# A change to a kernel

A Trainium2 kernel in raw Bass. Each change is traced through the code before it is run; then its result is given, and at the end why.

## The inputs

From the reference program:

~~~python
D_MODEL = 1024
BATCH = 1
SEQ = 256
DEPTH = 2
CHUNK = 64
GLA_HEADS = 4
GLA_DK = 64
GLA_DV = 128
GLA_RANK = 16
GLA_TAU = 16.0
RET_HEADS = 4
RET_DK = 128
RET_DV = 128
ROPE_BASE = 10000.0
D_FF = 2816
N_EXPERTS = 8
TOP_K = 2
D_FF_EXPERT = 1408
EPS = 1e-6
GLA_QK = GLA_HEADS * GLA_DK
GLA_V = GLA_HEADS * GLA_DV
RET_QK = RET_HEADS * RET_DK
RET_V = RET_HEADS * RET_DV
MIX_WIDTH = GLA_V + RET_V
IN_SPLITS = (GLA_QK, GLA_QK, GLA_V, GLA_V, GLA_RANK, RET_QK, RET_QK, RET_V, RET_V)
IN_WIDTH = sum(IN_SPLITS)
N_DENSE = (DEPTH + 1) // 2
N_MOE = DEPTH // 2
F32 = jnp.float32
CTX_LEN = 256
GRID_W = 64
MLA_HEADS = 8
QK_NOPE_DIM = 64
QK_ROPE_DIM = 32
QK_HEAD_DIM = QK_NOPE_DIM + QK_ROPE_DIM
V_HEAD_DIM = 64
Q_LORA_RANK = 256
KV_LORA_RANK = 128
MLA_OUT = MLA_HEADS * V_HEAD_DIM
CONV_DIM = 512
CONV_K = 3
D_IN = Q_LORA_RANK + KV_LORA_RANK + QK_ROPE_DIM + 3 * CONV_DIM
KV_COL_START = Q_LORA_RANK
KV_COL_END = Q_LORA_RANK + KV_LORA_RANK + QK_ROPE_DIM
N_MOD = 9
def setup_inputs(seed=0):
    out = dict(first_inputs(seed))
    for name, value in second_inputs(seed + 1).items():
        if name != "x":
            out[name + "_2"] = value
    return out
def setup_inputs(seed=0):
    import zlib
    import numpy as np
    out = dict(_drawn_inputs(seed))
    spreads = {}
    factors = {'norm_mix_g': 3.209,
     'norm_ffn_g': 2.944,
     'gla_b_alpha': 4.683,
     'gla_norm_g': 8.0,
     'ret_gn_g': 4.386,
     'ret_gn_b': 4.281,
     'ctx_2': 3.833,
     'b_ada_2': 3.21,
     'q_norm_w_2': 8.0,
     'kv_norm_w_2': 8.0}
    for name, (base, spread) in spreads.items():
        noise = np.random.default_rng([zlib.crc32(name.encode()), seed]).standard_normal(out[name].shape)
        drawn = base * np.exp(spread * noise) if base else spread * noise
        out[name] = __import__('jax').numpy.asarray(drawn.astype(out[name].dtype))
    for name, factor in factors.items():
        out[name] = (out[name] * factor).astype(out[name].dtype)
    return out
~~~

## The kernel

This version passes the check below. Parts that the changes do not touch are left out, as marked.

~~~python
import math
from contextlib import ExitStack
import numpy as np
import concourse.bass as bass
from concourse import mybir
F32 = mybir.dt.float32
F32R = mybir.dt.float32r
I32 = mybir.dt.int32
U32 = mybir.dt.uint32
ALU = mybir.AluOpType
ACT = mybir.ActivationFunctionType
AX = mybir.AxisListType
P = 128
D = 1024
KT = D // P
SEQ = 256
# ... lines 17 to 27 left out
GT = FFN_GROUP // P
D_FF = 2816
EXPERTS = 8
# ... lines 31 to 40 left out
MOE = "ffn1.1"
# ... lines 42 to 112 left out
def program(nc, a, out):
    ctx = ExitStack()
    with ctx:
# ... lines 116 to 125 left out
        X, _ = at("residual", 4096, [P, KT, 512])
# ... lines 127 to 129 left out
        RAW, _ = at("weights_raw", 3 * 2816, [P, 3, 2816])
        WS, ws_at = at("weights_split", 6 * FFN_GROUP, [P, 3, 2, FFN_GROUP], F32R)
        AH, ah_at = at("ada_halves", 3 * 1024, [P, 2, 4, 3 * P])
        AROW, _ = at("ada_rows", 384, [P, 3 * P])
        TAB, _ = at("tables", TABLE_W, [P, TABLE_W])
        MX, mx_at = at("mix_extra", 2048, [P, 2048])
        SUMS = [[at(f"ada_sums{i}{s}", 384, [P, 3 * P], F32, mx_at + 768 * i + 384 * s)[0] for s in range(2)] for i in range(2)]
        COLS, _ = at("vector_columns", PACKS * P, [P, PACKS * P])
        MOD1, _ = at("mod_first", 96, [P, 96])
        MOD2, _ = at("mod_second", 288, [P, 144, 2])
        COND1, _ = at("cond_first", 8, [P, KT])
        COND2, _ = at("cond_second", 16, [P, KT, 2])
        TRIG, trig_at = at("trig", 512, [P, 2, SEQ])
        CONDP1, _ = at("cond_first_padded", KT * 32, [P, KT, 32], F32, g_at + 2 * GT * 512 - 256)
        CONDP2, _ = at("cond_second_padded", KT * 32, [P, KT, 32], F32, trig_at)
        RS, _ = at("rstd", 512, [P, 512])
        AB, _ = at("norm_scale", 16, [P, KT, 2])
        HG, _ = at("half_gate", 16, [P, KT, 2])
        WAL, _ = at("w_alpha", 512, [16, DEPTH, 256])
        ROUT, _ = at("router_w", 64, [P, KT, EXPERTS])
        SMALL, _ = at("small", 96, [P, 96])
        IDX, _ = at("expert_index", 16, [P, 2, EXPERTS], U32)
        RANK_EXPERT, _ = at("rank_expert", EXPERTS, [P, EXPERTS], I32)
        BLOCKS, _ = at("block_tables", EXPERTS + MOE_BLOCKS, [P, EXPERTS + MOE_BLOCKS])
        PACK, _ = at("vector_rows", 512, [P, PACKS, P], F32, mx_at)
        AF = [at(f"ada_first{i}", KT * D, [P, KT, D], F32, w)[0] for i, w in enumerate((hn_at, g_at))]
        TOKX, _ = at("token_rows", 2048, [P, 2, D], F32, g_at + KT * D)
        TOKC, _ = at("context_rows", 2048, [P, 2, D], F32, g_at + 4096)
        ROWF = [at(f"first_rows{i}", 512, [P, 512], F32, w)[0] for i, w in enumerate((trig_at, mx_at + 1280))]
        POSI, _ = at("positions", 256, [1, SEQ], I32, mx_at + 512)
        POSF, _ = at("positions_float", 256, [1, SEQ], F32, mx_at + 768)
        ANG, _ = at("angles", 768, [P, 3, SEQ], F32, mx_at + 1024)
        QT, _ = at("gla_q", 512, [P, 2, SEQ], F32, g_at)
        KG, _ = at("gla_k", 512, [P, 2, SEQ], F32, g_at + 512)
        VG, _ = at("gla_v", 1024, [P, 2, 512], F32, g_at + 1024)
        RG_G, _ = at("gla_gate", 1024, [P, 4, SEQ], F32, g_at + 2048)
        RQ, _ = at("ret_q", 1024, [P, 4, SEQ], F32, g_at + 3072)
        RK, _ = at("ret_k", 1024, [P, 4, SEQ], F32, g_at + 4096)
        RV, _ = at("ret_v", 1024, [P, 2, 512], F32, g_at + 5120)
        RG_R, _ = at("ret_gate", 1024, [P, 4, SEQ], F32, g_at + 6144)
        GA, _ = at("gla_rank", 256, [16, SEQ], F32, g_at + 7168)
        GD, _ = at("gla_decay", 3584, [P, 7, 512], F32, g_at + 7424)
        QF, _ = at("gla_products", 2048, [P, 4, 512], F32, hn_at + 2048)
        KD, _ = at("gla_key_decayed", 1024, [P, 2, 512], F32, hn_at + 6144)
        SG, _ = at("gla_state", 768, [P, 3, 2, P], F32, hn_at + 7168)
        SC, _ = at("gla_scores", 1024, [P, 8, P], F32, mx_at)
        KR, _ = at("ret_key_rows", 1024, [P, 2, 4, P], F32, mx_at + 1024)
        QD, _ = at("ret_q_decayed", 1024, [P, 4, SEQ], F32, g_at)
        SR, _ = at("ret_scores", 1024, [P, 2, 4, P], F32, g_at + 6144)
        OG, _ = at("gla_out", 1024, [P, 4, SEQ], F32, g_at + 8448)
        OR, _ = at("ret_out", 1024, [P, 4, SEQ], F32, g_at + 9472)
        SR2 = [at(f"ret_state{i}", 512, [P, 4, P], F32, g_at + w)[0] for i, w in enumerate((2048, 2560, 10496))]
        MIXG, _ = at("gla_split", 2048, [P, 2, 4, SEQ], F32R, g_at)
        MIXR, _ = at("ret_split", 2048, [P, 2, 4, SEQ], F32R, g_at + 3072)
        SQO, _ = at("out_squares", 1024, [P, 1024], F32, ring_at)
        RTO, _ = at("out_rstd", 1024, [P, 8, P], F32, ring_at + 1024)
        HROW = [at(f"token_rows_split{i}", 2048, [P, 2, D], F32R, hn_at + 2048 + 4096 * i)[0] for i in range(2)]
        XB = [at(f"block_split{i}", 2048, [P, 2, KT, P], F32R, hn_at + 4096 * i)[0] for i in range(2)]
        W2R, _ = at("expert_down", W2_PAIRS * 2 * D, [P, W2_PAIRS, 2, D], F32, g_at)
        HID, _ = at("block_hidden", FFN_GROUP, [P, FFN_GROUP], F32, g_at + W2_PAIRS * 2 * D)
        HIDT, _ = at("block_hidden_turned", FFN_GROUP, [P, GT, P], F32, g_at + W2_PAIRS * 2 * D + FFN_GROUP)
        RTAB, _ = at("route_tables", 2 * P, [P, 2 * P], F32, trig_at + 256)
        YS, _ = at("block_out_split", 2048, [P, 2, D], F32R, ring_at)
        ROUTE, _ = at("routing", 512, [P, 512], F32, mx_at)
        GATES, _ = at("expert_gates", 768, [P, MOE_DENSE, SEQ], F32, mx_at + 512)
        GATE_DIAG, _ = at("gate_diagonals", 768, [P, MOE_DENSE, 2, P], F32, mx_at + 1280)
        PICK, _ = at("block_pick", 512, [P, 2, 2 * P], F32R, mx_at)
        SQUARES, _ = at("end_squares", 4096, [P, 2, KT, SEQ], F32, hn_at)
        END_DIAG, _ = at("end_diagonal", 256, [P, SEQ], F32, mx_at + 1280)
        PLACE = [at(f"block_place{i}", 256, [P, SEQ], F32R, mx_at + 512 + 256 * i)[0] for i in range(2)]
        SLOT_ROWS, _ = at("slot_rows", 512, [P, 2, SEQ], F32, mx_at + 1280)
        FIRST, _ = at("first_choice_place", 256, [P, SEQ], F32, mx_at + 1792)
# ... lines 202 to 204 left out
        CQ, _ = at("latents", 1536, [P, 3, 512], F32, g_at + 6160)
        CNQ, _ = at("q_latent_split", 2048, [P, 2, 2, 512], F32R, ring_at)
        CNK, _ = at("kv_latent_split", 1024, [P, 2, 512], F32R, g_at + 10240)
        KPE, _ = at("rope_key", 512, [QK, 512], F32, mx_at)
        CY, _ = at("conv_out", 1024, [P, 2, 512], F32, mx_at + 512)
        CV = [CY[:, 0, :], CY[:, 1, :], GC[0][:, :], GC[1][:, :]]
        RS2, _ = at("rstd_kv", 512, [P, 512], F32, mx_at + 1536)
        QH, _ = at("mla_q", 4096, [QK, 8, 512], F32, g_at)
        KH, _ = at("mla_k", 4096, [QK, 8, 512], F32, g_at + 4096)
        VH, _ = at("mla_v", 2048, [P, 4, 512], F32, g_at + 8192)
        PR, _ = at("mla_probs", 2048, [P, 4, 512], F32, ring_at)
        PT = [at(f"mla_probs_t{i}", 1024, [P, 2, 4, P], F32, w)[0] for i, w in enumerate((mx_at + 512, g_at + 10240))]
        DG, _ = at("mla_sum_diagonals", 512, [P, 4, P], F32, mx_at)
        XT, _ = at("final_rows", 2048, [P, 2, D], F32, g_at)
        XF, _ = at("final_columns", 2048, [P, KT, SEQ], F32, g_at + 2048)
        PS = [ctx.enter_context(nc.psum_tensor(f"bank{i}", [P, 512], F32)) for i in range(8)]
# ... lines 221 to 227 left out
        ada_half = [sem(f"ada_half{i}") for i in range(2)]
# ... lines 229 to 232 left out
        ada_used = sem("ada_used")
        ada_copied = sem("ada_copied")
        cond_padded = sem("cond_padded")
        ada_done = sem("ada_done")
# ... lines 237 to 242 left out
        mod_ready = sem("mod_ready")
# ... lines 244 to 283 left out
        S = stage
# ... lines 285 to 289 left out
        def load(w, c0, n, kts, cuts, k0=0):
# ... lines 291 to 313 left out
        for layer in range(DEPTH):
# ... lines 315 to 335 left out
        for layer in range(DEPTH):
# ... lines 337 to 355 left out
        for i, u in enumerate(units):
            last_unit[u[0]] = i
        def ffn_weights(name):
            i = int(name[-1])
            if name == "ffn1.0":
# ... lines 361 to 367 left out
        FFN = {"ffn1.0": (2, 256, 12), "ffn1.1": (EXPERTS, 256, 3), "ffna.0": (2, 512, 24), "ffnb.0": (2, 512, 12),
               "ffna.1": (2, 512, 24), "ffnb.1": (2, 256, 0)}
        ADA_TILES = 3
        ADA_COLS = ADA_TILES * P
# ... lines 372 to 390 stand in the diff
                return self.conds
            def chunk(self, g, c):
                return g * self.per + (self.chunks + c)
            def halves(self, g, c, h):
# ... lines 395 to 402 stand in the diff
            _tiles += x.n_turns * x.n
            _mods += x.n_turns
            _first += 0 if x.first_block else x.n_turns * x.n
# ... lines 406 to 418 left out
        def mod1(layer, chunk, k):
            return MOD1[:, layer * 48 + chunk * 8 + k:layer * 48 + chunk * 8 + k + 1]
# ... lines 421 to 425 left out
        def col(name, i=0, n=1, rows=P):
            return COLS[0:rows, COL[name] + i:COL[name] + i + n]
        ORDER = []
        for layer in range(DEPTH):
            ORDER += [f"in1.{layer}", f"out1.{layer}", f"ffn1.{layer}"]
        for layer in range(DEPTH):
            ORDER += [f"{n}.{layer}" for n in ("ffna", "in2", "uq", "ukv", "in3", "out2", "ffnb")]
        ends = {n: (PH[ORDER[i + 1]] if i + 1 < len(ORDER) else (len(units), len(blocks))) for i, n in enumerate(ORDER)}
        XU, _x = {}, 4
        for name in ORDER:
# ... lines 436 to 438 left out
            elif name in FFN:
                turns, T, _ = FFN[name]
                _x += turns * KT * (T // 256)
# ... lines 442 to 466 left out
        for name in ["start"] + ORDER:
            turns = FFN[name][0] if name in FFN and name != MOE else 1
# ... lines 469 to 493 left out
        def _(sp):
# ... lines 495 to 499 left out
            def load_block(n):
                w, c0, cols, kts, k0 = blocks[n]
# ... lines 502 to 514 left out
            def load_ffn(name):
                turns = FFN[name][0]
# ... lines 517 to 587 left out
            for n in range(4):
                c = n % 2 * 512
                sp.dma_start(AF[n // 2][:, :, c:c + 512], kcols(a["ada_w"][0], n * 512, 512)).then_inc(wide_full[n], 16)
# ... lines 591 to 594 left out
            sp.wait_ge(ada_done, 4)
# ... lines 596 to 613 left out
        def _(pe):
            mm = pe.matmul
            def passes(ps, w_parts, x_parts, first, last):
# ... lines 617 to 619 left out
                return mm(ps, wl, xh, start=False, stop=last)
# ... lines 621 to 638 left out
            def ada_half_rows(bank, condp, h):
                for j in range(4):
                    i = mm(PS[bank][32 * j:32 * j + 32, 0:ADA_COLS], condp[:, 4 * h + j, :], AH[:, h, j, :],
                           start=h == 0, stop=h == 1)
                i.then_inc(ada_used, 1)
            def ada_columns(place, rows, tiles, conds, bank=4):
                for t in range(tiles):
                    c = place + conds * t
                    i = mm(PS[bank][:, c:c + conds], rows[:, t * P:(t + 1) * P], tab("adapick")[:, 0:conds],
                           start=True, stop=True)
                i.then_inc(ada_done, 1)
            def first_modulation():
                for n in range(5):
                    if n < 4:
# ... lines 653 to 656 left out
                        for k in range(KT):
                            j = k % 4
                            i = mm(PS[(7, 0)[n % 2]][32 * j:32 * j + 32, :], CONDP1[:, k, :], AF[n // 2][:, k, c:c + 512],
                                   start=k < 4, stop=k >= 4)
                        i.then_inc(first_rows, 1)
# ... lines 662 to 675 stand in the diff
                n = norms[0]
                tiles = T // P
                pick = lambda t: tab("tokpick")[:, 7 - t:7 - t + tiles]
                pe.wait_ge(square_added, added + 6 * turns)
                for t in range(tiles):
                    mm(PS[6][:, 0:tiles], RS[:, t * P:(t + 1) * P], pick(t), start=t == 0, stop=False)
                for s in range(seg):
                    pe.wait_ge(square_ready, ready + 7 * turns + s + 1)
# ... lines 684 to 704 left out
            def ffn(name):
                turns, T, n_ada = FFN[name]
# ... lines 707 to 710 left out
                if name == "ffn1.0":
                    pe.wait_ge(cond_padded, 1)
                for g in range(turns):
                    for p in range(30):
# ... lines 715 to 729 left out
                        if n_ada:
                            ada_sums(g, ADA[name], p)
            def ada_sums(g, x, p):
                for c in range(x.per):
                    if p == x.sum_at[4 * c + 3] + 2:
                        if c == 0:
                            pe.wait_ge(mod_ready, g + x.mods)
                        pe.wait_ge(ada_used, x.halves(g, c, 1) + 2)
                        for t in range(ADA_TILES):
                            for s in range(x.conds_of(g, c)):
                                at_col = x.conds * (ADA_TILES * c + t) + s
                                i = mm(PS[4][:, at_col:at_col + 1], x.sums[c % 2][s][:, t * P:(t + 1) * P], tab("ones")[:, 0:1],
                                       start=True, stop=True)
                        i.then_inc(ada_done, 1)
            def experts():
                x, x0 = ADA[MOE], XU[MOE] + MOE_DENSE * KT
                def ada_rows(n, h):
                    pe.wait_ge(ada_half[h], 16 * (x.chunks + n + 1))
                    if h == 0:
                        pe.wait_ge(ada_copied, x.copied + n)
                    ada_half_rows(7, CONDP2, h)
                def ada_turned(n):
                    pe.wait_ge(ada_copied, x.copied + n + 1)
                    pe.wait_ge(mod_ready, x.mods + n)
                    ada_columns(0, AROW, ADA_TILES, 2, 6)
# ... lines 755 to 803 left out
                def turn(b):
                    for c, (c0, cn) in enumerate(UP_CHUNKS):
                        pe.wait_ge(S["moe_hidden"], 3 * b + c + 1)
                        if c == 0 and b == 0:
                            pe.wait_ge(mod_ready, x.mods + x.n_turns)
# ... lines 809 to 845 left out
                def dense(g):
                    dr, gh = DR[MOE], GH_AT[MOE]
                    n1, n2 = 1 + 2 * g, 2 + 2 * g
                    for p in range(30):
# ... lines 850 to 883 left out
                        if g == MOE_DENSE - 1 and p == 25:
                            pe.wait_ge(mod_ready, x.mods + n2 + 1)
# ... lines 886 to 919 left out
            def out1(name, layer):
# ... lines 921 to 927 left out
                        i.then_inc(unit_done, 1)
                pe.wait_ge(split_both, u0 + 2)
                for k in order:
# ... lines 931 to 946 stand in the diff
                for m in range(KT):
                    pe.wait_ge(x_updated, XU[name] + seg * (m - 1))
                    unit(u0 + m, (u0 + m) % 3, PS[2 + m % 2][:, 0:T], (hn(0, T), hn(1, T)))
# ... lines 950 to 965 left out
            for layer in range(DEPTH):
                T = SEQ
                norm("start" if layer == 0 else "ffn1.0", T)
# ... lines 969 to 983 left out
                def gla_scores():
                    pe.wait_ge(S["gla_products"], 5 * (layer + 1))
                    for kind, (bank, ki, qi) in enumerate(((2, 1, 0), (5, 3, 2))):
# ... lines 987 to 1009 left out
                def outputs(ready, place, scores, values, query, state, signal):
                    pe.wait_ge(*ready)
                    for h in range(HEADS):
                        for t in range(2):
                            b, c0 = PS[place(h)[0]], place(h)[1] + t * P
# ... lines 1015 to 1085 left out
                for i in range(29):
# ... lines 1087 to 1098 left out
                        unit_pair(u, slot, [PS[b][:, 0:T] for b in (0, 1)], (hn(0, T), hn(1, T)), wk)
                    elif i == 1:
                        pass
                    elif rows is not None:
# ... lines 1103 to 1119 stand in the diff
                norm(f"out1.{layer}", T)
                if layer == 0:
                    wait_h()
                    ffn("ffn1.0")
            def two_norms():
# ... lines 1125 to 1128 left out
                for j, (tile, c, ready) in enumerate(parts):
# ... lines 1130 to 1140 left out
            for layer in range(DEPTH):
# ... lines 1142 to 1152 left out
                def latent_sums():
                    pe.wait_ge(S["latent_squares"], 3 * (layer + 1))
                    parts = [(i, t, t) for t in range(Tq // P) for i in (0, 1)] + [(2, t, 4 + t) for t in range(4)]
                    for n, (i, t, c) in enumerate(parts):
# ... lines 1157 to 1235 left out
                pairs, done = att_pairs(layer), att_first(layer)
                first, per = 2 * done, len(pairs) // 4
# ... lines 1238 to 1283 left out
        def _(act):
# ... lines 1285 to 1289 left out
            def split(u, slot, raw, full, used):
# ... lines 1291 to 1295 left out
                act.activation(split_view(slot, 0, kts, n), raw, ACT.Copy).then_inc(split_high, 1)
# ... lines 1297 to 1344 left out
            def ffn(name):
                turns, T, n_ada = FFN[name]
                u0, n0 = PH[name]
                dr, gh = DR[name], GH_AT[name]
                last = name == "ffnb.1"
                ahead(u0 - 1, u0 + 2)
                table(ACT.Silu)
                def turn(g, more):
                    if n_ada:
                        ada_parts(g, ADA[name], 0)
                    for p in range(30):
# ... lines 1356 to 1362 left out
                        elif p < 2 * GT:
                            act.wait_ge(drained[1], g * GT + (dr[1] + f + 1))
                            act.activation(gs(0, T)[:, f, :], RING[:, 1, 0:T], ACT.Copy).then_inc(g_high, 1)
# ... lines 1366 to 1376 left out
            def ada_parts(g, x, p):
                for q, at_unit in enumerate(x.load_at):
                    c, h = q // 2, q % 2
                    if p == at_unit:
                        act.wait_ge(ada_used, x.halves(g, c, h))
                        act.dma_start(AH[:, h, :, :], x.view[g][c, h]).then_inc(ada_half[h], 16)
            def experts():
                x, x0 = ADA[MOE], XU[MOE] + MOE_DENSE * KT
                dr, gh = DR[MOE], GH_AT[MOE]
                def load_ada(n):
                    for h in range(2):
                        act.wait_ge(ada_used, x.halves(n, 0, h))
                        act.dma_start(AH[:, h, :, :], x.view[n][0, h]).then_inc(ada_half[h], 16)
                def copy_ada(n):
                    act.wait_ge(ada_used, x.halves(n, 0, 1) + 2)
                    act.wait_ge(ada_done, x.done(n, -1))
                    act.activation(AROW[:, :], PS[7][:, 0:ADA_COLS], ACT.Copy).then_inc(ada_copied, 1)
                    if n + 1 < x.n_turns:
                        load_ada(n + 1)
                def split_up(n):
# ... lines 1397 to 1399 left out
                    act.activation(up_split(n, 0), up_raw(n), ACT.Copy).then_inc(split_high, 1)
# ... lines 1401 to 1432 left out
                for g in range(MOE_DENSE):
                    for p in range(30):
# ... lines 1435 to 1443 left out
                        elif p < 2 * GT:
                            act.wait_ge(drained[1], g * GT + (dr[1] + f + 1))
                            act.activation(gs(0, SEQ)[:, f, :], RING[:, 1, 0:SEQ], ACT.Copy).then_inc(g_high, 1)
# ... lines 1447 to 1454 left out
                for b in range(MOE_BLOCKS):
# ... lines 1456 to 1460 left out
                    for c, (c0, cn) in enumerate(UP_CHUNKS):
                        act.activation(HID[:, c0:c0 + cn], PS[c][:, 0:cn], ACT.Silu).then_inc(S["moe_silu"], 1)
                    for c, (c0, cn) in enumerate(UP_CHUNKS):
                        act.wait_ge(S["moe_hidden_turned"], 3 * b + c + 1)
                        act.activation(HIDT[:, 4 * c:4 * c + cn // P, :].rearrange("p a b -> p (a b)"),
                                       PS[7 if c == 1 else 6][:, 0:cn], ACT.Copy).then_inc(S["moe_hidden_copied"], 1)
# ... lines 1467 to 1480 left out
                    for h in range(2):
                        act.wait_ge(*((S["moe_down"], GT * (b + 1)) if h else (S["moe_y_part"], b + 1)))
                        act.activation(YS[:, 0, h * 512:(h + 1) * 512], PS[4 + h][:, :], ACT.Copy,
                                       scale=SLOT_GATE[:, b % 4:b % 4 + 1]).then_inc(S["moe_y_high"], 1)
                table(ACT.Sqrt)
                for k in range(KT):
                    act.wait_ge(x_updated, x0 + KT * (MOE_BLOCKS - 1) + k + 1)
                    act.activation(SQUARES[:, 0, k, :], X[:, k, 0:SEQ], ACT.Square).then_inc(S["end_squares"], 1)
                    act.activation(SQUARES[:, 1, k, :], X[:, k, 0:SEQ], ACT.Square, scale=col("final_g", k))\
                        .then_inc(S["end_squares"], 1)
            def out_phase(name):
                u0, u1 = PH[name][0], ends[name][0]
                seg = SQ[name][2]
                for u in range(u0, u1):
                    ahead(u, u1 + (0 if name == "out1.1" else 2))
# ... lines 1496 to 1503 stand in the diff
            act.wait_ge(turned_out_cols, 1)
            act.activation(COND1[:, :], col("c", 0, KT), ACT.Silu).then_inc(S["cond_made"], 1)
            act.activation(COND2[:, :, 0], col("c_2", 0, KT), ACT.Silu).then_inc(S["cond_made"], 1)
            act.activation(COND2[:, :, 1], col("c_ctx_2", 0, KT), ACT.Silu).then_inc(S["cond_made"], 1)
            for layer in range(DEPTH):
# ... lines 1509 to 1517 left out
                if layer == 0:
                    for n in range(4):
                        act.wait_ge(first_rows, n + 1)
# ... lines 1521 to 1529 stand in the diff
                u0, _ = PH[name]
                dr = DR[name]
                def gate_log():
# ... lines 1533 to 1539 left out
                def gla_keys():
                    act.wait_ge(S["gla_keys_turned"], layer + 1)
                    act.activation(KD[:, 1, :], PS[7][:, :], ACT.Copy).then_inc(S["gla_keys_copied"], 1)
                def ret_keys():
                    act.wait_ge(S["ret_keys_turned"], layer + 1)
                    for t in range(2):
                        for h in range(HEADS):
                            act.activation(KR[:, t, h, :], PS[5 + t][:, h * P:(h + 1) * P], ACT.Copy,
                                           scale=tab("ret_key")[:, h:h + 1]).then_inc(S["ret_keys_copied"], 1)
                def ret_copy():
                    act.wait_ge(S["ret_outputs"], layer + 1)
                    for j in range(2):
                        x = act.activation(OR[:, 2 * j:2 * j + 2, :].rearrange("p a b -> p (a b)"), PS[2 + j][:, :], ACT.Copy)
# ... lines 1553 to 1561 left out
                def gla_copy():
                    for h in range(HEADS):
                        c = (h // 2) * SEQ
                        x = act.activation(OG[:, h, :], PS[2 + h % 2][:, c:c + SEQ], ACT.Copy, scale=col("gla_norm_g", 4 * layer + h))
# ... lines 1566 to 1571 left out
                def ret_split():
                    act.wait_ge(S["ret_weighted"], 4 * (layer + 1))
                    act.activation(MIXR[:, 0, :, :], OR[:, :, :], ACT.Copy).then_inc(S["ret_high"], 1)
# ... lines 1575 to 1579 left out
                if layer:
                    ada_parts(0, ADA["in1.1"], 0)
# ... lines 1582 to 1584 left out
                for i in range(29):
                    ahead(u0 + i, 10 ** 9)
                    if layer == 0 and 5 <= i <= 12:
                        k = i - 5
                        act.wait_ge(x_updated, 8)
                        if k >= 3:
# ... lines 1591 to 1604 stand in the diff
                        act.wait_ge(unit_done, u0 + i + 1)
                        c = (i // 2 + 1) % 2 * 256
                        for t in range(2):
                            act.activation((RV if i < U_GV else VG)[:, t, c:c + 256], PS[t][:, 0:256], ACT.Copy)\
                                .then_inc(drained[t], 1)
                    elif U_RG <= i:
                        what = ((RG_R, RG_G)[i >= U_GG][:, (i - U_RG) % 4, :], ps[:, 0:SEQ], ACT.Silu)
                    if what:
                        act.wait_ge(unit_done, u0 + i + 1)
# ... lines 1614 to 1621 stand in the diff
                out_phase(f"out1.{layer}")
                root(T)
                if layer == 0:
                    norm_high(T, ab, lambda k, s: mod1(0, 3, k))
                    ffn("ffn1.0")
# ... lines 1627 to 1634 left out
            for layer in range(DEPTH):
# ... lines 1636 to 1646 left out
                def conv_gate(u, i, j, dst):
# ... lines 1648 to 1650 left out
                    act.activation(dst[j % 2][:, 0:Tq], PS[i % 2][:, 0:Tq], ACT.Copy).then_inc(drained[i % 2], 1)
                for i in range(10):
                    ahead(u0 + i, 10 ** 9)
                    if i < 3:
                        act.wait_ge(unit_done, u0 + i + 1)
                        Tu = Tq if i < 2 else T
                        act.activation(CQ[:, i, 0:Tu], PS[i % 2][:, 0:Tu], ACT.Copy).then_inc(drained[i % 2], 1)
# ... lines 1658 to 1669 left out
                    if i == 8:
                        for j, Tu in ((0, Tq), (1, Tq), (2, T)):
                            act.wait_ge(S["latent_scaled"], 3 * layer + j + 1)
                            dst = CNQ[:, 0, j, 0:Tu] if j < 2 else CNK[:, 0, :]
                            act.activation(dst, CQ[:, j, 0:Tu], ACT.Copy).then_inc(S["latent_high"], 1)
                u0, _ = PH[f"uq.{layer}"]
                for i in range(2):
                    ahead(u0 + i, 10 ** 9)
                    act.wait_ge(unit_done, u0 + i + 1)
                    for h in range(4):
                        act.activation(QH[:, 4 * i + h, 0:Tq], PS[h][0:QK, 0:Tq], ACT.Copy).then_inc(drained[h], 1)
                u0, _ = PH[f"ukv.{layer}"]
                for i in range(2):
                    ahead(u0 + i, 10 ** 9)
                    act.wait_ge(unit_done, u0 + i + 1)
                    for h in range(4):
                        act.activation(KH[0:NOPE, 4 * i + h, :], PS[h][0:NOPE, :], ACT.Copy).then_inc(drained[h], 1)
# ... lines 1687 to 1694 left out
                def conv_split(j):
                    act.wait_ge(S["conv_made"], 4 * layer + j + 1)
                    act.activation(hn(0, Tq)[:, 4 + j, :], CV[j][:, 0:Tq], ACT.Copy).then_inc(S["conv_high"], 1)
# ... lines 1698 to 1700 left out
                pairs, done = att_pairs(layer), att_first(layer)
                first, per = 2 * done, len(pairs) // 4
                for n in range(len(pairs) + 2):
# ... lines 1704 to 1716 left out
                    if 1 <= n <= len(pairs):
                        w = 512 - pairs[n - 1][2] * P
                        for i in (2 * n - 2, 2 * n - 1):
                            act.wait_ge(S["att_turned"], first + i + 1)
                            if n >= 3:
                                act.wait_ge(S["att_done"], done + n - 2)
                            act.activation(PT[n % 2 ^ 1][:, i % 2, 0:w // P, :].rearrange("p a b -> p (a b)"),
                                           PS[5 + i % 2][:, 0:w], ACT.Copy).then_inc(S["att_copied"], 1)
                    if n >= 2 and (n - 1) % per == 0:
                        j = (n - 1) // per - 1
                        act.wait_ge(S["att_done"], done + n - 1)
                        act.activation(hn(0, Tq)[:, j, :], PS[j % 2][:, 0:Tq], ACT.Copy).then_inc(S["att_high"], 1)
# ... lines 1729 to 1733 left out
            for k in range(KT):
                act.wait_ge(turned, KT + k + 1)
                act.activation(XT[:, :, k * P:(k + 1) * P], PS[2 + k % 2][:, 0:SEQ].rearrange("p (t n) -> p t n", t=2),
                               ACT.Copy).then_inc(turned_out, 1)
        @blk.gpsimd
        def _(pool):
            pool.sem_inc(ada_used, 2)
        @blk.vector
        def _(dve):
# ... lines 1743 to 1766 left out
            def add_square(m, T, ready, added):
# ... lines 1768 to 1770 left out
                tt(RS[:, 0:T], RS[:, 0:T], square_tile(m, T), ALU.add).then_inc(square_added, 1)
# ... lines 1772 to 1800 left out
            def residual(m, s, ps, gate, prev=None):
# ... lines 1802 to 1804 left out
                stt(X[:, m, c], ps, gate, X[:, m, c], ALU.mult, ALU.add).then_inc(x_updated, 1)
            summed_at = [0, 0]
            def sum_quarter(g, x, q):
                c, k0 = q // 4, q % 4 * 2
                conds = x.conds_of(g, c)
                for k in (k0, k0 + 1):
                    if k % 4 == 0:
                        dve.wait_ge(ada_half[k // 4], g * (16 * x.per) + 16 * (x.chunks + c + 1))
                    if k == 0:
                        dve.wait_ge(ada_done, x.done(g, c - 2))
                    for s in range(conds):
                        w, cond = AH[:, k // 4, k % 4, :], (COND1[:, k:k + 1] if x.first_block else COND2[:, k, s:s + 1])
                        out = x.sums[c % 2][s][:, :]
                        if k == 0:
                            i = ts(out, w, cond, None, ALU.mult)
                        else:
                            if k == 4 and s == conds - 1:
                                dve.wait_ge(ada_used, x.halves(g, c, 0) + 2)
                            else:
                                dve.wait_ge(vector_steps, summed_at[s])
                            i = stt(out, w, cond, out, ALU.mult, ALU.add)
                        if k % 4 == 3 and s == conds - 1:
                            i.then_inc(ada_used, 1)
                        else:
                            i.then_inc(vector_steps, 1)
                            steps[0] += 1
                            summed_at[s] = steps[0]
            def ffn(name, gate):
                turns, T, n_ada = FFN[name]
# ... lines 1834 to 1836 left out
                last = name == "ffnb.1"
                ahead(u0 - 1, u0 + 2)
                def turn(g, more):
                    for p in range(30):
# ... lines 1841 to 1866 left out
                        if n_ada and p == 29:
                            x = ADA[name]
                            dve.wait_ge(ada_done, x.done(g, x.per - 1))
                            if name == "ffn1.0":
                                tt(MOD1[:, g * n_ada + 48:(g + 1) * n_ada + 48], PS[4][:, 0:n_ada],
                                   col("ada_b", 48 + g * n_ada, n_ada), ALU.add).then_inc(mod_ready, 1)
                            else:
                                bias = COLS[:, bass.ds(g * n_ada + (COL["b_ada_2"] + x.first), n_ada)]
                                tt(MOD2[:, bass.ds(g * n_ada + x.first, n_ada), :],
                                   PS[4][:, 0:2 * n_ada].rearrange("p (a b) -> p a b", b=2),
                                   bias.unsqueeze(2).broadcast_to([P, n_ada, 2]), ALU.add).then_inc(mod_ready, 1)
                for g in range(turns):
                    turn(g, not last or g + 1 < turns)
                if n_ada:
                    dve.wait_ge(mod_ready, ADA[name].mods + turns)
                if not last:
                    next_split[0] = ends[name][0] + 2
                dve.wait_ge(x_updated, x0 + turns * KT * seg)
            def experts(gate, prepare):
# ... lines 1886 to 1905 left out
                def place(b):
# ... lines 1907 to 1910 left out
                    stt(PLACE[b % 2][:, :], SLOT_ROWS[:, 1, :], row, FIRST[:, :], ALU.is_equal, ALU.add).then_inc(S["moe_placed"], 1)
# ... lines 1912 to 1924 left out
                def add_modulation(n):
                    dve.wait_ge(ada_done, x.done(n, 0))
                    bias = COLS[:, COL["b_ada_2"] + ADA_TILES * n:COL["b_ada_2"] + ADA_TILES * (n + 1)]
                    tt(MOD2[:, ADA_TILES * n:ADA_TILES * (n + 1), :], PS[6][:, 0:2 * ADA_TILES].rearrange("p (a b) -> p a b", b=2),
                       spread(bias, ADA_TILES, 2), ALU.add).then_inc(mod_ready, 1)
# ... lines 1930 to 1950 left out
                tt(r(80, 8, 2), choice[:, 0:2, :], choice[:, 2:4, :], ALU.add).then_inc(S["moe_routed"], 1)
# ... lines 1952 to 2033 left out
                for b in range(MOE_BLOCKS):
# ... lines 2035 to 2038 left out
                    for c, (c0, cn) in enumerate(UP_CHUNKS):
                        dve.wait_ge(S["moe_silu"], 3 * b + c + 1)
                        dve.wait_ge(*((S["moe_up_part"], 2 * b + c + 1) if c < 2 else (unit_done, EXP_U + UP_UNITS * (b + 1))))
                        tt(HID[:, c0:c0 + cn], HID[:, c0:c0 + cn], PS[3 + c][:, 0:cn], ALU.mult).then_inc(S["moe_hidden"], 1)
# ... lines 2043 to 2065 left out
                        stt(YS[:, 1, c], PS[4 + h][:, :], SLOT_GATE[:, b % 4:b % 4 + 1], YS[:, 0, c].bitcast(F32),
                            ALU.mult, ALU.subtract).then_inc(S["moe_y_split"], 1)
                b = MOE_BLOCKS - 1
                for k in range(KT):
# ... lines 2070 to 2079 stand in the diff
                for u in range(u0, u1):
                    ahead(u, u1 + (0 if name == "out1.1" else 2))
                    m = u - u0
                    if m >= 2:
                        add_square(m - 1, T, SQ[name][0] + m, SQ[name][1] + m - 2)
                    dve.wait_ge(unit_done, u + 1)
                    for s in range(seg):
                        residual(m, s, PS[(0 if name[:4] == "out1" else 2) + m % 2][:, s * 256:s * 256 + 256], gate(m, s))
                    if between:
                        between(m)
                dve.wait_ge(x_updated, XU[name] + KT * seg)
# ... lines 2091 to 2097 left out
            def token_columns(banks, at_token, done):
                for b in range(4):
                    dve.wait_ge(turned, done + b + 1)
# ... lines 2101 to 2103 left out
            pad_cond(CONDP1, COND1[:, :].unsqueeze(2), 1)
# ... lines 2105 to 2111 left out
            dve.wait_ge(ada_done, 4)
            tt(MOD1[:, 0:16], PS[4][:, ADA_COLS:ADA_COLS + 16], col("ada_b", 0, 16), ALU.add).then_inc(mod_ready, 1)
            dve.wait_ge(mod_ready, 1)
# ... lines 2115 to 2132 left out
            for layer in range(DEPTH):
                T = SEQ
                mod = lambda chunk, k=None, layer=layer: (
# ... lines 2136 to 2250 left out
                def ret_centre():
                    dve.wait_ge(S["ret_means"], layer + 1)
                    for j in range(2):
                        o = OR[:, 2 * j:2 * j + 2, :].rearrange("p a b -> p (a b)")
                        stt(o, PS[5 + j][:, :], -1.0 / P, o, ALU.mult, ALU.add).then_inc(S["ret_centred"], 1)
                def ret_scale():
                    dve.wait_ge(S["ret_spread"], layer + 1)
                    for h in range(HEADS):
                        c = (h % 2) * SEQ
                        stt(OR[:, h, :], OR[:, h, :], col("ret_gn_g", 4 * layer + h), PS[5 + h // 2][:, c:c + SEQ],
                            ALU.mult, ALU.mult).then_inc(S["ret_scaled"], 1)
                    for h in range(HEADS):
                        dve.wait_ge(S["ret_scaled"], 4 * layer + h + 1)
                        posted(U_RG + h)
                        stt(OR[:, h, :], OR[:, h, :], col("ret_gn_b", 4 * layer + h), RG_R[:, h, :], ALU.add, ALU.mult)\
# ... lines 2266 to 2269 left out
                def rope(x, bank, turned_, signal):
# ... lines 2271 to 2276 left out
                    tt(x[:, :, :], x[:, :, :], OR[:, :, :], ALU.add).then_inc(signal, 1)
# ... lines 2278 to 2284 left out
                for i in range(29):
# ... lines 2286 to 2297 left out
                        dst = RK[:, i - U_RK, :]
                    if dst is not None:
                        dve.wait_ge(unit_done, u0 + i + 1)
                        src = ps[0:16, 0:SEQ] if i == U_GA else ps[:, 0:SEQ]
# ... lines 2302 to 2309 stand in the diff
                        token_columns((2, 3, 6, 7), SEQ, 4)
                    if layer == 0 and 7 <= i <= 13:
                        k = i - 6
                        dve.wait_ge(context_squared, k + 1)
                        if k > 1:
# ... lines 2315 to 2331 stand in the diff
                    norm_apply(T)
                    ffn("ffn1.0", lambda m, s: mod(5, m))
            def columns(chunk, seg, half, layer):
                i = layer * 72 + chunk * 8
                for s in range(seg):
                    scale_columns(MOD2[:, i + 8:i + 16, s], col("norm_w_2", layer * 24 + (chunk // 3) * 8, 8), s)
                    if half:
                        link(ts(HG[:, :, s], MOD2[:, i + 16:i + 24, s], 0.5, None, ALU.mult))
            def prepare():
                dve.wait_ge(mod_ready, ADA[MOE].mods + ADA[MOE].n_turns)
                columns(0, 2, True, 0)
            def two_rstds():
# ... lines 2344 to 2357 left out
                for k in range(KT):
                    stt(X[:, k, 0:SEQ], X[:, k, 0:SEQ], col("final_g", k), PS[4][:, 0:SEQ], ALU.mult, ALU.mult).then_inc(x_updated, 1)
# ... lines 2360 to 2362 left out
            for layer in range(DEPTH):
                T = 512
                Tq = 512 if layer == 0 else SEQ
                def mod(chunk, k, s, layer=layer):
                    i = layer * 72 + chunk * 8 + k
                    return MOD2[:, i, s:s + 1]
# ... lines 2369 to 2397 left out
                for i in range(10):
# ... lines 2399 to 2405 left out
                    if i == 5:
# ... lines 2407 to 2410 left out
                        tt(KPE[r, 0:SEQ], KPE[r, 0:SEQ], CY[r, 0, 0:SEQ], ALU.add).then_inc(S["key_rope_made"], 1)
# ... lines 2412 to 2441 left out
                def query_rope(j):
# ... lines 2443 to 2453 left out
                    tt(q, q, turned_, ALU.add).then_inc(S["q_rope_made"], 1)
# ... lines 2455 to 2468 left out
                pairs, done = att_pairs(layer), att_first(layer)
                first, per = 2 * done, len(pairs) // 4
# ... lines 2471 to 2520 left out
~~~

## The check

Each version is built for the chip and then run in the instruction-level simulator with its race detector on. The run must end, and the outputs must be finite and agree with the reference within bounds. A version can fail by a data race, a semaphore race, a deadlock, NaN or inf, wrong values, a read of memory that it has not written, or a refusal by the build. The simulator fills memory that was never written with NaN and refuses most reads of bytes that still belong to an earlier tile. The race detector takes semaphore waits and drains, with what follows from them, as order. Queue order serves between TensorE's matmuls and transposes, except in the row-tile case below; on another engine it does not order a compute instruction's write after an earlier compute instruction's read, whatever the distance. It also counts as data races, when nothing orders them, two engines on one PSUM bank and 32-partition quadrant, reads included; two matmuls from different row tiles of one tiling mode into one bank and quadrant; and two Pool instructions in which different Q7 cores both read or both write the same 16 partitions, the cores being counted from each operand's start partition. A wait on an engine's compute instruction covers its earlier compute instructions. Most reads of SBUF or PSUM bytes last written under another tensor's name are refused, padding included.

## Change 1, to the kernel above

~~~diff
--- before.py
+++ after.py
@@ -372,19 +372,27 @@
         IN_CHUNKS = 11
         class AdaTurns:
             def __init__(self, name, chunks, tiles, mods, first):
-                turns, _, self.n = FFN[name] if name in FFN else (1, SEQ, 24)
-                self.name, self.conds = name, 1 if name in ("ffn1.0", "in1.1") else 2
+                turns, _, self.n = FFN[name] if name in FFN else (1, SEQ, 24 if name == "in1.1" else 33)
+                self.name, self.conds = name, 1 if name in ("in1.0", "ffn1.0", "in1.1") else 2
                 self.chunks, self.tiles, self.mods, self.first = chunks, tiles, mods, first
                 self.per, self.n_turns = self.n // ADA_TILES, turns
                 self.copied = IN_CHUNKS
                 self.sum_at = [2 + 25 * q // (4 * self.per) for q in range(4 * self.per)]
                 self.load_at = [0 if q < 2 else self.sum_at[2 * q - 3] + 1 for q in range(2 * self.per)]
                 self.first_block, self.sums = self.conds == 1, SUMS
-                if name == "in1.1":
+                if name[:3] == "in1":
                     self.sums = [[RAW[:, i, 2048:2048 + ADA_COLS]] for i in range(2)]
-                    self.sum_at = [2 + q + (q >= 20) for q in range(4 * self.per)]
+                    if name == "in1.1":
+                        self.sum_at = [2 + q + (q >= 20) for q in range(4 * self.per)]
+                    else:
+                        last = [1 + 3 * c for c in range(8)] + [28, 31, 34, 36]
+                        self.sum_at = [last[c] - 1 + j * (last[c + 1] - last[c]) // 4 for c in range(11) for j in range(4)]
+                        for c in range(11):
+                            self.sum_at[4 * c + 3] = last[c + 1] - 2
                     self.load_at = [0 if q < 2 else self.sum_at[2 * q - 3] + 1 for q in range(2 * self.per)]
                 w, c0 = (a["ada_w"][1], 24 * P * (name == "in1.1")) if self.first_block else (a["w_ada_2"][first // 72], first % 72 * P)
+                if name == "in1.0":
+                    w, c0 = a["ada_w"][0], 15 * P
                 self.view = w[:, c0:c0 + turns * self.n * P].rearrange(
                     "(h k p) (g c n) -> g c h p k n", p=P, k=4, g=turns, n=ADA_COLS)
             def conds_of(self, g, c):
@@ -395,8 +403,7 @@
                 return g * (2 * self.per) + (2 * (self.chunks + c) + h + 1)
             def done(self, g, c):
                 return g * self.per + (4 + self.chunks + c + 1)
-        in_view = a["ada_w"][0][:, 15 * P:48 * P].rearrange("(h k p) (c n) -> c h p k n", p=P, k=4, n=ADA_COLS)
-        ADA, _chunks, _tiles, _mods, _first = {}, IN_CHUNKS, 48, 2, 0
+        ADA, _chunks, _tiles, _mods, _first = {"in1.0": AdaTurns("in1.0", 0, 15, 1, 0)}, IN_CHUNKS, 48, 3, 0
         for _n in ("ffn1.0", "in1.1", "ffn1.1", "ffna.0", "ffnb.0", "ffna.1"):
             x = ADA[_n] = AdaTurns(_n, _chunks, _tiles, _mods, _first)
             _chunks += x.n_turns * x.per
@@ -662,14 +669,6 @@
                     if n >= 1:
                         pe.wait_ge(first_copied, n)
                         ada_columns(ADA_COLS + 4 * (n - 1), ROWF[(n - 1) % 2], 4, 1)
-            def in_modulation(i):
-                c, h = (i - 2) // 2, i % 2
-                if h == 0 and 1 <= c <= IN_CHUNKS:
-                    pe.wait_ge(ada_copied, c)
-                    ada_columns(ADA_COLS + 15 + 3 * (c - 1), AROW, ADA_TILES, 1)
-                if 0 <= c < IN_CHUNKS:
-                    pe.wait_ge(ada_half[h], 16 * (c + 1))
-                    ada_half_rows(4, CONDP1, h)
             norms = [0]
             def norm(stage, T):
                 ready, added, seg, turns = SQ[stage]
@@ -931,16 +930,15 @@
                     pe.wait_ge(S["mixed"], 5 * layer + (1 if k >= 4 else k + 2))
                     for m in (0, 1):
                         products(m, k)
-                if layer:
-                    ada_sums(0, ADA["in1.1"], 29)
-                    ada_sums(0, ADA["in1.1"], 30)
+                x = ADA[f"in1.{layer}"]
+                ada_sums(0, x, 29)
+                ada_sums(0, x, 30)
                 for m in range(2, KT):
                     pe.wait_ge(x_updated, XU[name] + m - 1)
                     pe.wait_ge(split_both, u0 + m + 1)
                     for k in order:
                         products(m, k)
-                    if layer:
-                        ada_sums(0, ADA["in1.1"], 29 + m)
+                    ada_sums(0, x, 29 + m)
             def out_phase(name, T):
                 u0, _ = PH[name]
                 seg = T // 256
@@ -1103,17 +1101,14 @@
                         unit_rows(u, i - rows, T)
                     else:
                         unit(u, slot, ps[:, 0:T], (hn(0, T), hn(1, T)))
-                    if layer == 0:
-                        in_modulation(i)
                     if layer == 0 and i == 3:
                         pe.wait_ge(tokens_loaded, 32)
                         turn_tokens(TOKC, (2, 3, 6, 7))
-                    if layer and i < 28:
-                        ada_sums(0, ADA["in1.1"], i)
+                    if i < 28:
+                        ada_sums(0, ADA[name], i)
                     if i in extra:
                         extra[i]()
-                if layer:
-                    ada_sums(0, ADA["in1.1"], 28)
+                ada_sums(0, ADA[name], 28)
                 posted(27)
                 posted(28)
                 out1(f"out1.{layer}", layer)
@@ -1496,8 +1491,8 @@
                     m = u - u0 - 1
                     if m >= 0:
                         square(m, 256 * seg, XU[name] + seg * (m + 1))
-                    if name == "out1.1":
-                        ada_parts(0, ADA["in1.1"], 30 + m)
+                    if name[:4] == "out1":
+                        ada_parts(0, ADA["in1." + name[-1]], 30 + m)
                 table(ACT.Sqrt)
                 last_square(name, XU[name] + seg * KT)
             act.wait_ge(S["first_turned"], 1)
@@ -1521,9 +1516,7 @@
                         if n >= 2:
                             act.wait_ge(ada_done, n - 1)
                         act.activation(ROWF[n % 2][:, :], PS[(7, 0)[n % 2]][:, :], ACT.Copy).then_inc(first_copied, 1)
-                    for h in range(2):
-                        act.wait_ge(ada_used, h + 1)
-                        act.dma_start(AH[:, h, :, :], in_view[0, h]).then_inc(ada_half[h], 16)
+                    ada_parts(0, ADA["in1.0"], 0)
                 ahead(PH[f"in1.{layer}"][0] - 1, 10 ** 9)
                 norm_high(T, ab, lambda k, s: mod1(layer, 0, k))
                 name = f"in1.{layer}"
@@ -1591,14 +1584,6 @@
                             act.wait_ge(context_added, k - 2)
                         act.activation(RS[:, SEQ:512] if k == 0 else RING[:, k % 2, 0:SEQ], X[:, k, SEQ:512], ACT.Square)\
                             .then_inc(context_squared, 1)
-                    c, h = (i - 3) // 2, (i - 3) % 2
-                    if layer == 0 and 0 <= c < IN_CHUNKS:
-                        act.wait_ge(ada_used, 2 * c + h + 3)
-                        if c + 1 < IN_CHUNKS:
-                            act.dma_start(AH[:, h, :, :], in_view[c + 1, h]).then_inc(ada_half[h], 16)
-                        if h == 1:
-                            act.wait_ge(ada_done, 4 + c)
-                            act.activation(AROW[:, :], PS[4][:, 0:ADA_COLS], ACT.Copy).then_inc(ada_copied, 1)
                     ps = PS[i % 2]
                     what = None
                     if i in (14, 16, 18, 20):
@@ -1614,8 +1599,8 @@
                         act.activation(*what).then_inc(drained[i % 2], 1)
                     if i in extra:
                         extra[i]()
-                    if layer and i:
-                        ada_parts(0, ADA["in1.1"], i)
+                    if i:
+                        ada_parts(0, ADA[name], i)
                 for h in range(HEADS):
                     act.wait_ge(S["gla_weighted"], 4 * layer + h + 1)
                     act.activation(MIXG[:, 0, h, :], OG[:, h, :], ACT.Copy).then_inc(S["gla_high"], 1)
@@ -2070,10 +2055,10 @@
                     dve.wait_ge(S["moe_scattered"], 4 * b + k // 2 + 1)
                     residual(k, 0, PS[(2, 3, 0, 1)[k // 2]][:, k % 2 * SEQ:(k % 2 + 1) * SEQ], gate(k), x0 + KT * (b - 1) + k + 1)
                 dve.wait_ge(x_updated, x0 + KT * MOE_BLOCKS)
-            def mixer_sums(i):
-                for q, at_unit in enumerate(ADA["in1.1"].sum_at):
+            def mixer_sums(x, i):
+                for q, at_unit in enumerate(x.sum_at):
                     if i == at_unit:
-                        sum_quarter(0, ADA["in1.1"], q)
+                        sum_quarter(0, x, q)
             def out_phase(name, T, gate, between=None):
                 u0, u1 = PH[name][0], ends[name][0]
                 seg = T // 256
@@ -2302,8 +2287,7 @@
                         dve.tensor_copy(dst, src).then_inc(drained[i % 2], 1)
                     if i in extra:
                         extra[i]()
-                    if layer:
-                        mixer_sums(i)
+                    mixer_sums(ADA[name], i)
                     if layer == 0 and i == 9:
                         angles()
                     if layer == 0 and i == 4:
@@ -2315,17 +2299,16 @@
                             dve.wait_ge(context_added, k - 1)
                         tt(RS[:, SEQ:512], RS[:, SEQ:512], RING[:, k % 2, 0:SEQ], ALU.add).then_inc(context_added, 1)
                 if layer == 0:
-                    dve.wait_ge(ada_done, 4 + IN_CHUNKS)
-                    tt(MOD1[:, 16:48], PS[4][:, ADA_COLS + 16:ADA_COLS + 48], col("ada_b", 16, 32), ALU.add)\
-                        .then_inc(mod_ready, 1)
+                    dve.wait_ge(ada_done, ADA["in1.0"].done(0, 2))
+                    tt(MOD1[:, 16:24], PS[4][:, 1:9], col("ada_b", 16, 8), ALU.add).then_inc(mod_ready, 1)
                 gla_scale()
                 dve.wait_ge(mod_ready, 2)
-                out_phase(f"out1.{layer}", T, lambda m, s: mod(2, m), (lambda m: mixer_sums(29 + m)) if layer else None)
-                if layer:
-                    x = ADA["in1.1"]
-                    dve.wait_ge(ada_done, x.done(0, x.per - 1))
-                    tt(MOD1[:, 72:96], PS[4][:, 0:24], col("ada_b", 72, 24), ALU.add).then_inc(mod_ready, 1)
-                    dve.wait_ge(mod_ready, x.mods + 1)
+                out_phase(f"out1.{layer}", T, lambda m, s: mod(2, m), lambda m, x=ADA[name]: mixer_sums(x, 29 + m))
+                x = ADA[name]
+                dve.wait_ge(ada_done, x.done(0, x.per - 1))
+                c0, p0 = (72, 0) if layer else (24, 9)
+                tt(MOD1[:, c0:c0 + 24], PS[4][:, p0:p0 + 24], col("ada_b", c0, 24), ALU.add).then_inc(mod_ready, 1)
+                dve.wait_ge(mod_ready, x.mods + 2 - layer)
                 scale_columns(mod(4), col("norm_ffn_g", 8 * layer, 8), 0)
                 norm_rstd(T)
                 if layer == 0:
~~~

### Trace

1. The hunks in order.
- `AdaTurns`: "in1.0" becomes an instance with n = 33, 11 chunks, one condition. Sums go in `RAW[:, i, 2048:2432]`, with a new `sum_at` and a view of `ada_w[0]` from column 15*P.
- `in_view` goes; `_mods` starts at 3.
- PE: `in_modulation` is removed. It held PS[4] rows, the AROW columns and waits on `ada_copied`.
- PE `out1` and the unit loop: `ada_sums` now runs for both layers (PS[4], `ada_used`, `ada_done`).
- ACT: `ada_parts` replaces the AH loads. The block that copies PS[4] to AROW and increments `ada_copied` is removed.
- DVE: `mixer_sums(x, i)` runs in both layers. MOD1 16:24 is read from PS[4] 1:9 after `done(0, 2)`, and MOD1 24:48 after out1.

2. Schedule for in1.0. `last` = [1,4,7,10,13,16,19,22,28,31,34,36]. `sum_at[4c+3] = last[c+1] - 2` gives 2,5,8,11,14,17,20,26,29,32,34 for c = 0..10. PE sums a chunk at that value plus 2: p = 4,7,10,13,16,19,22,28,31,34,36. The loop covers p < 28, the call after it covers 28, and out1 covers 29, 30 and 31 to 36. Every chunk is visited once.

3. `ada_used`: Pool gives 2. The loads of chunk 0 wait 1 and 2, so they start. DVE increments at k = 3 and k = 7, giving 3 and 4 for chunk 0. The k = 4 wait is `halves(0,0,0)+2` = 3, met by the k = 3 increment. PE waits `halves(0,0,1)+2` = 4. Middle chunk 7: PE waits 16+2 = 18, which is 2 + 16. Last chunk 10: 22+2 = 24. ffn1.0 starts at chunks = 11, whose first half waits 23. The count closes.

4. Loads at a middle trip. Chunk 8, half 0 loads at `sum_at[29]+1` = 22+1 = 23 and waits 17, which DVE gives at i = 22. Half 1 loads at `sum_at[31]+1` = 27 and waits 18, given at i = 26. DVE needs these at 27 and 28. There is no cycle here.

5. `ada_done`: first_modulation gives 4; in1.0 adds 11, so 15. `done(0,c)` = 5 + c. ffn1.0 has done(0,0) = 4+11+1 = 16. That agrees.

6. `mod_ready`: 1 after MOD1 0:16, 2 after 16:24, 3 after 24:48. `x.mods + 2 - layer` = 3 for layer 0. ffn1.0 has mods 3 and ends at 5. in1.1 has mods 5 and waits 6. This closes.

7. Values. The view starts at tile 15, so PS[4] column j holds tile 15+j. Columns 1:9 are tiles 16 to 23, the last in chunk 2 (columns 6 to 8), and `done(0,2)` = 7 matches. Columns 9:33 are tiles 24 to 47. The mapping is right.

8. RAW beyond 2048: do weight blocks overwrite the sums? A 256-column block of 8 k-tiles is 2048 words, below the sums. The SP load lines are left out. The first writer of each sums region is `ts` at k = 0. A sums buffer is reused after `done(g, c-2)`, so PE has finished reading it. Nothing printed breaks this.

9. PS[4]: is the early read of MOD1 16:24 ordered against every PE write to that bank? DVE issues `tt(MOD1[:, 16:24], PS[4][:, 1:9], ...)` after its 29-trip loop, having waited `ada_done` for 7. The old code waited `4 + IN_CHUNKS` = 15, after the last modulation write. Chunks 3 to 7 may now write the bank around this read.

10. DVE's other waits cover some of them. Chunk 8, quarter 0 has `sum_at[32]` = `last[8]-1` = 27, so at i = 27 DVE waits `done(0,6)` = 11. That orders chunks 0 to 6 before the read. Chunk 7 signals 12. DVE first waits for 12 at chunk 9, k = 0, at `sum_at[36]` = 30, inside out_phase and after the read.

11. Is PE's chunk 7 ordered after the DVE read instead? At p = 28 PE waits `ada_used` for 18, given by DVE at i = 26, before the read. It then writes PS[4] columns 21 to 23 on all 128 partitions. DVE's i = 28 increments also precede the read. Chunks 8 to 10 are safe, because chunk 8's last quarter is at 29, after the read in DVE order, and PE waits for it.

12. Could an unseen extra order chunk 7? PE's extras run inside the loop, and `ada_sums(0, ADA[name], 28)` follows them all. A PE signal from an extra therefore cannot cover that matmul, and the next PE signals belong to out1. For the other direction, PE would need to wait, before p = 28, on something DVE does after the read. The first such thing is the read's own `mod_ready` increment, to 2, but `ada_sums` waits only for 1 there; `gla_scale()` and out_phase come next, and they feed `gla_weighted`, `mixed` and out1. The bodies of the extras are left out, but their place leaves no usual edge. The Trainium skill's PSUM page ("PSUM — Partial Sum Buffer") says that two engines on one bank and quadrant collide even at disjoint columns, so the different columns do not help. The read and chunk 7's write are unordered, a bank race in layer 0.

13. `ada_copied`: who increments it now? The removed ACT block gave 11. `self.copied = IN_CHUNKS` stays 11. The one printed increment left is `copy_ada`. In experts, `ada_rows(0, 0)` waits `x.copied + 0` = 11 with the semaphore at 0. `copy_ada(0)` waits for `ada_used` from those same rows. PE would wait for ever in ffn1.1, a second fault, met much later than the one in layer 0.

14. The remaining places. The final read of PS[4] 9:33 waits `done(0,10)` = 15, after all writes. ffn1.0's first chunk waits `mod_ready` 3 before it writes PS[4]. Both close.

15. Weighing. The counts for `ada_used`, `ada_done` and `mod_ready` close. Two faults remain. The earlier is DVE's read of PS[4] after waiting only for chunk 2, while PE's chunk 7 write at p = 28 is unordered with it. The later is the wait on `ada_copied` for 11 in the expert phase, which nothing printed can satisfy. The race lies in the first mixer and is met long before the hang, so the forecast is a data race on PSUM bank 4, with the hang next in rank.

Verdict before the run: it fails with a data race (chance of passing: 2 in 100).

### Result

The version failed with a data race.

~~~text
PsumBankConflict: PSUM bank conflict (core 0): DVE READ(bank4) and the earlier PE WRITE(bank4) both use PSUM bank 4, partitions 0-31, and nothing orders them: the earlier instruction is PE instruction #932 and engine DVE is only synchronized with PE instructions through #903.
Prior Instruction I-2736 :  PE Matmult out=[dt.float32@bank4_set+23:[[512, 128], [1, 1]]] in=[dt.float32@tables_57_set+128:[[2367, 128], [1, 1]], dt.float32@weights_raw_53_set+5120:[[8448, 128], [1, 128]]] start_tensor_calc=True stop_tensor_calc=True tile_size=(128, 128) tile_position=(0, 0)  update:S[ada_done]++1
Current Instruction I-24290 : DVE TensorTensor wait:S[ada_done]>=7 out=[dt.float32@mod_first_64_set+16:[[96, 128], [1, 8]]] in=[dt.float32@bank4_set+1:[[512, 128], [1, 8]], dt.float32@vector_columns_63_set+16:[[512, 128], [1, 8]]] op=AluOpType.add  update:S[mod_ready]++1
~~~

## Trying a fix

Steps 9 to 12 found this race. DVE's read of `bank4_set+1` waits for `ada_done` 7; PE #932 writes `bank4_set+23`, column 23, the last of chunk 7. PE is covered only through #903. Step 13's `ada_copied` count is the same change's second fault and is mended too.

~~~diff
--- before.py
+++ after.py
@@ -377,5 +377,5 @@
                 self.chunks, self.tiles, self.mods, self.first = chunks, tiles, mods, first
                 self.per, self.n_turns = self.n // ADA_TILES, turns
-                self.copied = IN_CHUNKS
+                self.copied = 0
                 self.sum_at = [2 + 25 * q // (4 * self.per) for q in range(4 * self.per)]
                 self.load_at = [0 if q < 2 else self.sum_at[2 * q - 3] + 1 for q in range(2 * self.per)]
@@ -745,5 +745,5 @@
                 def ada_rows(n, h):
                     pe.wait_ge(ada_half[h], 16 * (x.chunks + n + 1))
-                    if h == 0:
+                    if h == 0 and n:
                         pe.wait_ge(ada_copied, x.copied + n)
                     ada_half_rows(7, CONDP2, h)
@@ -2300,5 +2300,5 @@
                         tt(RS[:, SEQ:512], RS[:, SEQ:512], RING[:, k % 2, 0:SEQ], ALU.add).then_inc(context_added, 1)
                 if layer == 0:
-                    dve.wait_ge(ada_done, ADA["in1.0"].done(0, 2))
+                    dve.wait_ge(ada_done, ADA["in1.0"].done(0, 7))
                     tt(MOD1[:, 16:24], PS[4][:, 1:9], col("ada_b", 16, 8), ALU.add).then_inc(mod_ready, 1)
                 gla_scale()
~~~

`done(0, 7)` is 12, the signal of PE's sums at p = 28, and those need only DVE's work at i = 26, so no cycle is visible. Chunk 8 waits for `ada_used` 20, which DVE gives after the read. With `copied` 0 the expert copies count from 1. The remaining risk is in left-out lines: SP loads that reach the sums kept in RAW, or an order that the old `ada_copied` waits supplied. A pass is likelier than not. Chance of passing: 76 in 100.

The patched version passed the check.

The pass bears out that waiting for 12 orders the read; it does not prove the `and n` guard alone, and the patched version was not run on a chip. "those need only DVE's work at i = 26" is too narrow: `ada_used` 18 is the sums' own wait, but PE reaches them in program order only behind its units and extras, whose waits are partly left out. That no cycle lies there is shown by the pass, not by the printed lines. The patch cures the fault; with it `gla_scale()`, which follows the read on DVE, also comes after chunk 7's sums. A PE wait for `mod_ready` 2 directly before `ada_sums(0, ADA[name], 28)`, after unit 28, would order the two the other way; it was not run.

## Why change 1 failed

The Trainium skill's PSUM page gives the deciding rule: two engines on one bank and quadrant collide even at disjoint columns. Ready columns are therefore not enough: both the read and the sums span all 128 partitions, so every matmul into the bank has to be ordered before the read or after it. Before the change the wait for `4 + IN_CHUNKS` = 15 protected the read from the modulation matmuls.

The second fault's rule is that a wait's base is the count of the increments left before it.

On a chip. The race is exposed too: by that page, accesses that overlap in time raise `PSUM_COLLISION`, and colliding readers mostly get wrong data. Whether they overlap on a chip was not run.

The trace in hindsight. The forecast was right. Steps 10 and 11 decided it, and named the very chunk that the message shows.

Step 9 is false where it says "Chunks 3 to 7 may now write the bank around this read": the wait for 11 covers 3 to 6, leaving only chunk 7, as step 10 then corrects.

Step 12 rested on left-out extras; the message confirms that they add no order. Step 8 rested on left-out SP load lines; the patched version's pass supports it.

Step 13's second fault, the `ada_copied` wait for 11, was not run, since the race came first. The patched version does not have it: `self.copied = 0` matches the increments left.

To carry over. When a PSUM read is moved to an earlier semaphore value because its own columns are ready, check that every matmul into that bank and quadrant is ordered either before the read or after it. When a producer block is removed, recount the base values of the waits on its semaphore.
